# A change to a kernel

A Trainium2 kernel in raw Bass. Each change is traced through the code before it is run; then its result is given, and at the end why.

## The inputs

From the reference program:

~~~python
D_MODEL = 1024
BATCH = 1
SEQ = 2048
DEPTH = 1
DEC_BATCH = 1
DEC_SEQ = 64
PAST_LEN = 128
CHUNK = 64
MIX_WIDTH = D_MODEL
ATTN_WIDTH = MIX_WIDTH // 2
POOL_WIDTH = MIX_WIDTH - ATTN_WIDTH
HEAD_DIM = 64
N_HEADS = ATTN_WIDTH // HEAD_DIM
POOL_WINDOWS = (2, 4, 8, 16)
N_POOL_GROUPS = len(POOL_WINDOWS)
POOL_GROUP = POOL_WIDTH // N_POOL_GROUPS
POOL_HIST = max(POOL_WINDOWS) - 1
Q_BLOCK = 128
EPS = 1e-6
IN_COLS = 4 * ATTN_WIDTH + N_HEADS + 2 * POOL_WIDTH
kernel_name = "fox_pool_hybrid_stream_step"
_drawn_inputs = setup_inputs
def setup_inputs(seed: int = 0) -> dict:
    key = jax.random.key(seed)
    ks = jax.random.split(key, 20)
    f32 = jnp.float32
    D = D_MODEL
    nrm = lambda k, s: jax.random.normal(k, s, f32)
    return {
        "x_prompt": nrm(ks[0], (BATCH, SEQ, D)),
        "x_sample": nrm(ks[1], (DEC_BATCH, DEC_SEQ, D)),
        "c_prompt": nrm(ks[2], (BATCH, D)),
        "c_sample": nrm(ks[3], (DEC_BATCH, D)),
        "cache_k": nrm(ks[4], (DEPTH, DEC_BATCH, PAST_LEN, N_HEADS, HEAD_DIM)),
        "cache_v": nrm(ks[5], (DEPTH, DEC_BATCH, PAST_LEN, N_HEADS, HEAD_DIM)),
        "cache_logf": jax.nn.log_sigmoid(nrm(ks[6], (DEPTH, DEC_BATCH, PAST_LEN, N_HEADS)) + 2.0),
        "state_pool": nrm(ks[7], (DEPTH, DEC_BATCH, POOL_HIST, POOL_WIDTH)),
        "norm_g": 1.0 + 0.05 * nrm(ks[8], (DEPTH, D)),
        "w_ada": 0.3 * D ** -0.5 * nrm(ks[9], (DEPTH, D, 3 * D)),
        "b_ada": 0.02 * nrm(ks[10], (DEPTH, 3 * D)),
        "w_in": D ** -0.5 * nrm(ks[11], (DEPTH, D, IN_COLS)),
        "b_f": 0.1 * nrm(ks[12], (DEPTH, N_HEADS)),
        "w_pool": POOL_GROUP ** -0.5 * nrm(ks[13], (DEPTH, N_POOL_GROUPS, POOL_GROUP, POOL_GROUP)),
        "pool_scale": 1.0 + 0.1 * nrm(ks[14], (DEPTH, POOL_WIDTH)),
        "w_out": MIX_WIDTH ** -0.5 * nrm(ks[15], (DEPTH, MIX_WIDTH, D)),
        "final_g": 1.0 + 0.05 * nrm(ks[16], (D,)),
    }
def setup_inputs(seed=0):
    import zlib
    import numpy as np
    out = dict(_drawn_inputs(seed))
    spreads = {}
    factors = {'cache_k': 8.0, 'cache_v': 8.0, 'cache_logf': 8.0, 'state_pool': 8.0, 'pool_scale': 7.873}
    for name, (base, spread) in spreads.items():
        noise = np.random.default_rng([zlib.crc32(name.encode()), seed]).standard_normal(out[name].shape)
        drawn = base * np.exp(spread * noise) if base else spread * noise
        out[name] = __import__('jax').numpy.asarray(drawn.astype(out[name].dtype))
    for name, factor in factors.items():
        out[name] = (out[name] * factor).astype(out[name].dtype)
    return out
~~~

## The kernel

This version passes the check below. Parts that the changes do not touch are left out, as marked.

~~~python
from contextlib import ExitStack
import concourse.bass as bass
from concourse import mybir
F32 = mybir.dt.float32
F32R = mybir.dt.float32r
BF16 = mybir.dt.bfloat16
ALU = mybir.AluOpType
ACT = mybir.ActivationFunctionType
AX = mybir.AxisListType.X
P = 128
D = 1024
KT = D // P
SEQ = 2048
DEC = 64
PAST = 128
HEADS = 8
DH = 64
# ... lines 18 to 20 left out
HIST = 15
A = 512
T = SEQ + DEC
TC = T + PAST
NQ = SEQ // P
# ... lines 26 to 33 left out
ROW_CP, ROW_CS, ROW_G, ROW_B, ROW_PS, NROWS = 0, 8, 16, 24, 48, 52
class Scope(ExitStack):
    def __init__(self, nc, tag):
        super().__init__()
        self.nc, self.tag = nc, tag
    def sb(self, name, shape, dt=F32):
        return self.enter_context(self.nc.sbuf_tensor(f"{self.tag}_{name}", shape, dt))
    def ps(self, name, shape, dt=F32):
        return self.enter_context(self.nc.psum_tensor(f"{self.tag}_{name}", shape, dt))
    def sem(self, name):
        return self.enter_context(self.nc.semaphore(f"{self.tag}_{name}"))
def raw(x):
    return x.bitcast(F32)
class Tile:
    def __init__(self, n, kind, g):
        self.n, self.kind, self.g = n, kind, g
        base = {"K": COL_K, "Q": COL_Q, "U": COL_U, "PG": COL_PG, "AG": COL_AG}[kind]
        self.col = base + g * P
        self.split = kind in ("K", "Q")
class Chunk:
    def __init__(self, i, tile, c):
        self.i, self.tile, self.c = i, tile, c
        self.c0, self.n = CHUNKS[c]
class Use:
    def __init__(self, j, slots):
        self.j, self.slot, self.turn = j, j % slots, j // slots
TILE_ORDER = ([("K", 0), ("Q", 0)] + [(kind, g) for g in range(GROUPS) for kind in ("U", "PG")]
              + [(kind, g) for g in range(1, PAIRS) for kind in ("Q", "K")] + [("AG", g) for g in range(PAIRS)])
TILES = [Tile(n, kind, g) for n, (kind, g) in enumerate(TILE_ORDER)]
TILE_CHUNKS = [Chunk(NCH * t.n + c, t, c) for t in TILES for c in range(NCH)]
# ... lines 64 to 68 left out
ACC_RING, M_RING, F_RING, ROW_RING, HL_RING, D_RING = 5, 3, 2, 2, 2, 2
def project_events():
    ev = []
    pools = {("U", 2): [0], ("U", 4): [1], ("PG", 1): [2], ("PG", 2): [3], ("PG", 3): [4]}
    mixes = {("PG", 1): 0, ("PG", 2): 1, ("PG", 3): 2}
    for t in TILES:
        if t.n + 1 < len(TILES):
            ev.append(("weights", t.n + 1))
        for c in range(NCH):
            ch = TILE_CHUNKS[NCH * t.n + c]
            ev.append(("chunk", ch))
            prev = TILE_CHUNKS[ch.i - 1] if ch.i else None
# ... lines 81 to 85 left out
            late = TILES[t.n - 1].g if t.n and TILES[t.n - 1].kind == "PG" and c < 2 else None
# ... lines 87 to 102 left out
M_USES = uses(lambda kind, x: kind in ("cache", "state", "f_sum", "f_turn", "k_rows", "mix", "tails"), M_RING)
# ... lines 104 to 124 left out
ROW_USES = {key: Use(j, ROW_RING) for key, j in ROW_EV.items()}
# ... lines 126 to 128 left out
def stage_project(nc, io, keep, dram):
# ... lines 130 to 132 left out
    HALF = A // 2
    V_HALF = ((0, HALF + HEADS), (HALF + HEADS, VC))
    GATE_AT = 3
    with Scope(nc, "prj") as s:
# ... lines 137 to 141 left out
        st = s.sb("st", [P, 6, NT])
# ... lines 143 to 162 left out
        with Scope(nc, "til") as b:
# ... lines 164 to 171 left out
            row = [b.sb(f"row{n}", [P, 512]) for n in range(ROW_RING)]
# ... lines 173 to 183 left out
            sb_ = b.sb("sb", [P, HIST + 512])
# ... lines 185 to 213 left out
        cols, ident = keep["cols"], keep["ident"]
        rows = ah[0:NROWS, KT - 1, 528:528 + P]
# ... lines 216 to 221 left out
        pair = sc[:, :].rearrange("p (w k) -> p k w", w=2)
# ... lines 223 to 245 left out
        def u_pieces(c0, n):
            prompt = min(n, max(0, SEQ - c0))
            pieces = [(HIST + c0, 0, prompt)] if prompt else []
            return pieces + ([(U_DEC + HIST + c0 + prompt - SEQ, prompt, n - prompt)] if prompt < n else [])
        def k_blocks(ch):
            end = min(ch.n, SEQ - ch.c0)
            blocks = [(o, min(P, end - o)) for o in range(0, end, P)]
            return blocks + ([(end, ch.n - end)] if end < ch.n else [])
        def k_groups(ch):
            blocks = k_blocks(ch)
            whole = sum(1 for o, n in blocks if n == P)
            return [(0, P, whole)] + [(b, n, 1) for b, (o, n) in enumerate(blocks) if n < P]
        def k_dst(ch, b, n, count):
            off, _ = k_blocks(ch)[b]
# ... lines 260 to 269 left out
        def row_z(key):
            before = [k for k, v in ROW_USES.items() if v.j == ROW_USES[key].j - ROW_RING and k[0] == "z"]
# ... lines 272 to 304 left out
        def _(sp):
# ... lines 306 to 330 left out
            for kind, x in PROJECT_EVENTS:
# ... lines 332 to 368 left out
                elif kind == "z":
# ... lines 370 to 372 left out
                    for part, src in enumerate((ohi, olo)):
                        sp.dma_start(dram["z"][part, PAIRS + g, :, p0:p0 + w], raw(src[use.slot][:, 0:w])).then_inc(hl_out[use.slot], 16)
                elif kind == "tails":
# ... lines 376 to 378 left out
                    sp.dma_start(dst, row[use.slot][0:HIST, :]).then_inc(row_out[use.slot], 16)
# ... lines 380 to 382 left out
            for n in range(2):
                sp.wait_ge(hl_out[n], 32 * sum(1 for v in HL_USES.values() if v.slot == n))
                sp.wait_ge(of_out[n], 16 * sum(1 for k, v in F_USES.items() if v.slot == n and k not in ("cache", "state")
                                               and TILE_CHUNKS[k].tile.kind == "AG"))
                sp.wait_ge(row_out[n], 16 * sum(row_dmas(k) for k, v in ROW_USES.items() if v.slot == n))
        @block.gpsimd
        def _(pool):
# ... lines 390 to 405 left out
            for t in range(NT):
                n = rows_of(t)
                pool.wait_ge(hi_ok, t + 1)
                pool.tensor_tensor(hlo[:, :, t * P:t * P + n], hf[:, t % 2, :].rearrange("p (k c) -> p k c", k=KT)[:, :, 0:n],
                                   raw(hhi[:, :, t * P:t * P + n]), ALU.subtract).then_inc(lo_ok, 1)
            for t in TILES:
                pool.wait_ge(wt_hi, t.n + 1)
                pool.tensor_tensor(wlo[t.n % 2][:, :, :], wraw[:, :, :], raw(whi[t.n % 2][:, :, :]),
                                   ALU.subtract).then_inc(wt_lo, 1)
        @block.tensor
        def _(pe):
            def turn(t):
# ... lines 418 to 436 left out
            def value(t):
# ... lines 438 to 452 left out
            pe.transpose(ada[0][:, 0:NROWS], rows[:, :], ident[0:NROWS, 0:NROWS]).then_inc(turned, 1)
# ... lines 454 to 474 left out
            for kind, x in PROJECT_EVENTS:
                key = (kind, x.i if kind in ("chunk", "k_rows") else x)
                if key in M_USES and M_USES[key].j >= M_RING:
                    pe.wait_ge(m_free, M_USES[key].j - M_RING + 1)
                bank = mps[M_USES[key].slot] if key in M_USES else None
                if kind == "chunk":
# ... lines 481 to 483 left out
                    before = x.i - ACC_RING
                    if before in SPLIT_CHUNKS:
                        pe.wait_ge(free_d, SPLIT_CHUNKS.index(before) + 1)
                    elif before >= 0:
                        pe.wait_ge(free_a, PLAIN_CHUNKS.index(before) + 1)
# ... lines 489 to 521 left out
                elif kind == "k_rows":
                    pe.wait_ge(kf_ok, K_CHUNKS.index(x.i) + 1)
# ... lines 524 to 541 left out
        def _(act):
# ... lines 543 to 574 left out
            def values(t):
                n, b = rows_of(t), v_slot(t)
                if t >= 0:
                    src = vps[t % 2][0:n, :, 0:HALF]
                    act.wait_ge(v_full, t + 1)
                    if t >= 1:
                        act.wait_ge(v_out[b], 16 * (v_uses(t) - (b == 0)))
                    act.activation(v_full_of(t)[0:n], src, ACT.Copy).then_inc(vf_ok, 1)
                else:
                    act.wait_ge(cv_in, 16)
                    src = v_full_of(t)
                if t >= 1:
                    act.wait_ge(vs_out[b], 16 * v_uses(t))
                for d, x in zip(split_slots(t, True), heads(src)):
                    last = act.activation(d[0:n], x, ACT.Copy)
                last.then_inc(vhi_ok, 1)
# ... lines 591 to 603 left out
            act.activation(sc[:, :], cols[:, ROW_CP:ROW_CP + 2 * KT], ACT.Silu).then_inc(silu_ok, 1)
# ... lines 605 to 632 left out
            for kind, x in PROJECT_EVENTS:
                if kind == "weights":
                    weights(x)
                elif kind == "chunk":
                    t, src = x.tile, acc[x.i % ACC_RING][:, 0:x.n]
                    act.wait_ge(full, x.i + 1)
                    if t.kind in ("K", "AG"):
                        use = F_USES[x.i]
                        before = of_before(use)
                        if before in ("cache", "state"):
                            m_wait(act, m_done, (before, 0), 1)
                        elif before is not None and TILE_CHUNKS[before].tile.kind == "K":
                            m_wait(act, m_done, ("k_rows", before), 1)
# ... lines 646 to 657 left out
                    elif t.kind == "U":
                        if x.c == 0 and t.g >= 1:
                            act.wait_ge(d_ok, NP * t.g)
                        for to, a0, n in u_pieces(x.c0, x.n):
                            last = act.activation(u[:, to:to + n], src[:, a0:a0 + n], ACT.Copy)
                        last.then_inc(free_a, 1)
                    if t.split:
                        use = HL_USES[x.i]
                        if use.turn:
                            act.wait_ge(hl_out[use.slot], 32 * use.turn)
                        act.activation(ohi[use.slot][:, 0:x.n], src, ACT.Copy, scale=SCALE if t.kind == "Q" else 1.0).then_inc(split_hi, 1)
                elif kind == "cache":
                    use = HL_USES["cache"]
                    m_wait(act, m_done, ("cache", 0), 1)
                    if use.turn:
                        act.wait_ge(hl_out[use.slot], 32 * use.turn)
# ... lines 674 to 680 left out
                elif kind == "z":
                    use, w = HL_USES[x], PARTS[x[1]][1]
                    m_wait(act, m_free, ("mix", x), 1)
                    act.wait_ge(hl_out[use.slot], 32 * use.turn)
                    act.activation(ohi[use.slot][:, 0:w], row[ROW_USES["z", x].slot][:, 0:w], ACT.Copy).then_inc(z_hi, 1)
        @block.vector
        def _(dve):
            def stats(t):
# ... lines 689 to 691 left out
                dve.tensor_scalar(r[1], r[0], 1.0 / D, EPS, ALU.mult, ALU.add).then_inc(var, 1)
# ... lines 693 to 695 left out
                dve.tensor_scalar(r[4], r[3], r[3], r[1], ALU.mult, ALU.mult).then_inc(nr, 1)
                dve.wait_ge(nr, 3 * t + 1)
                dve.tensor_scalar(r[5], r[4], -0.5, 1.5, ALU.mult, ALU.add).then_inc(nr, 1)
                dve.wait_ge(nr, 3 * t + 2)
                dve.tensor_scalar(r[5], r[5], r[3], None, ALU.mult).then_inc(nr, 1)
            def modulate(t):
# ... lines 702 to 707 left out
                for k in range(KT):
                    dve.tensor_scalar(hf[:, t % 2, k * P:k * P + n], src[:, k * P:k * P + n],
                                      keep["scale"][:, k, which:which + 1], keep["shift"][:, k, which:which + 1],
                                      ALU.mult, ALU.add).then_inc(hf_ok, 1)
            def lows(t):
# ... lines 713 to 715 left out
                if t >= 0:
                    last = dve.tensor_tensor(fx[0:n, :, t], vps[t % 2][0:n, 0, HALF:HALF + HEADS], bfb[0:n, :], ALU.add)
                if t == NT - 1:
                    last.then_inc(f_step, 1)
                for d, x, hi in zip(split_slots(t, False), heads(src), split_slots(t, True)):
                    last = dve.tensor_tensor(d[0:n], x, raw(hi[0:n]), ALU.subtract)
                last.then_inc(vlo_ok, 1)
            def pool_part(g, p):
                i, (p0, w), win_n = g * NP + p, PARTS[p], WINDOWS[g]
                count = d_count[0]
                def step(ins):
# ... lines 727 to 730 left out
                dve.wait_ge(free_a, PLAIN_CHUNKS.index(NCH * tile_of["U", g] + chunk) + 1)
# ... lines 732 to 755 left out
                dve.tensor_tensor(dlo[i % D_RING][:, 0:w], d, raw(dhi[i % D_RING][:, 0:w]), ALU.subtract).then_inc(d_ok, 1)
# ... lines 757 to 759 left out
            dve.wait_ge(turned, 1)
            dve.tensor_copy(cols[:, :], ada[0][:, 0:NROWS]).then_inc(cols_ok, 1)
            dve.wait_ge(cols_ok, 1)
            dve.tensor_scalar(one_b[:, :], cols[:, ROW_B + KT:ROW_B + 2 * KT], 1.0, None, ALU.add).then_inc(ab, 1)
            stats(0)
            stats(1)
            for k in range(KT):
# ... lines 767 to 770 left out
                dve.tensor_tensor(vlo_w[:, k, :], vraw[:, k, :], raw(vhi_w[:, k, :]), ALU.subtract).then_inc(w_lo, 1)
# ... lines 772 to 783 left out
            dve.tensor_tensor(keep["scale"][:, :, :], keep["scale"][:, :, :],
                              cols[:, ROW_G:ROW_G + KT].unsqueeze(2).broadcast_to(wide), ALU.mult).then_inc(ab, 1)
# ... lines 786 to 804 left out
            def step(ins):
# ... lines 806 to 826 left out
            for h in range(HEADS):
                last = dve.tensor_tensor_scan(cum[:, 1:NQ, h], one[:, 0:NQ - 1], lf[:, 0:NQ - 1, h], 0.0, ALU.mult, ALU.add)
            last.then_inc(f_ok, 1)
            for kind, x in PROJECT_EVENTS:
                if kind == "chunk" and x.tile.split:
                    use = HL_USES[x.i]
                    dve.wait_ge(split_hi, SPLIT_CHUNKS.index(x.i) + 1)
                    dve.scalar_tensor_tensor(out=olo[use.slot][:, 0:x.n], in0=acc[x.i % ACC_RING][:, 0:x.n],
                                             scalar=SCALE if x.tile.kind == "Q" else 1.0, in1=raw(ohi[use.slot][:, 0:x.n]),
                                             op0=ALU.mult, op1=ALU.subtract).then_inc(free_d, 1)
                elif kind == "cache":
                    use = HL_USES["cache"]
                    dve.wait_ge(z_hi, 1)
                    dve.tensor_tensor(olo[use.slot][:, :], mps[M_USES["cache", 0].slot][:, :], raw(ohi[use.slot][:, :]),
                                      ALU.subtract).then_inc(m_free, 1)
# ... lines 842 to 848 left out
                elif kind == "f_turn":
                    bank = mps[M_USES["f_turn", 0].slot]
                    dve.wait_ge(f_hi, 2)
                    for n, ps in ((0, slice(0, P)), (1, slice(0, 2 * HEADS))):
                        src, hi = bank[ps, n * P:(n + 1) * P], raw(fhi[ps, n, :])
                        dve.tensor_scalar(fr[ps, 1, n, :], hi, -1.0, None, ALU.mult).then_inc(f_part, 1)
                        dve.tensor_tensor(fr[ps, 0, n, :], src, hi, ALU.subtract).then_inc(f_part, 1)
                        last = dve.scalar_tensor_tensor(out=fr[ps, 2, n, :], in0=src, scalar=-1.0, in1=hi, op0=ALU.mult, op1=ALU.add)
                        last.then_inc(m_free if n else f_part, 1)
                elif kind == "k_rows":
                    use, key = ROW_USES["k_rows", x.i], ("k_rows", x.i)
                    m_wait(dve, m_done, key, 1)
                    if row_free(key):
                        dve.wait_ge(row_out[use.slot], row_free(key))
                    if row_z(key):
                        dve.wait_ge(z_lo, row_z(key))
                    for b, n, count in k_groups(x):
                        bs = slice(b * P, (b + count) * P)
                        last = dve.tensor_copy(row[use.slot][0:n, bs], mps[M_USES[key].slot][0:n, bs])
                    last.then_inc(m_free, 1)
                elif kind == "pool":
                    if x == (0, 0):
# ... lines 871 to 875 left out
                        dve.tensor_tensor(wplo[:, :, :], wp, raw(wphi[:, :, :]), ALU.subtract).then_inc(wp_ok, 1)
                        dve.wait_ge(wp_ok, 2)
                    pool_part(*x)
                elif kind == "z":
                    g, p = x
                    (p0, w), key = PARTS[p], ("mix", x)
                    use, hl = ROW_USES["z", x], HL_USES[x]
                    zf = row[use.slot][:, 0:w]
                    chunk = NCH - 1 if p >= 3 else p
                    dve.wait_ge(free_a, PLAIN_CHUNKS.index(NCH * tile_of["PG", g] + chunk) + 1)
                    m_wait(dve, m_done, key, 1)
# ... lines 887 to 890 left out
                    dve.scalar_tensor_tensor(out=zf, in0=mps[M_USES[key].slot][:, 0:w], scalar=cols[:, ROW_PS + g:ROW_PS + g + 1],
                                             in1=gsc[:, p0:p0 + w], op0=ALU.mult, op1=ALU.mult).then_inc(m_free, 1)
                    dve.wait_ge(z_hi, 2 + g * NP + p)
                    dve.tensor_tensor(olo[hl.slot][:, 0:w], zf, raw(ohi[hl.slot][:, 0:w]), ALU.subtract).then_inc(z_lo, 1)
                elif kind == "tails":
                    use, key = ROW_USES["tails", x], ("tails", x)
                    m_wait(dve, m_done, key, 1)
                    if row_free(key):
                        dve.wait_ge(row_out[use.slot], row_free(key))
                    if row_z(key):
                        dve.wait_ge(z_lo, row_z(key))
                    dve.tensor_copy(row[use.slot][0:HIST, :], mps[M_USES[key].slot][0:HIST, :]).then_inc(m_free, 1)
class Step:
    def __init__(self, index, head, c):
        self.index, self.head, self.c = index, head, c
        self.pair, self.e = divmod(head, 2)
        self.blocks, self.pieces, self.units, self.outs = [], [], [], []
class Block:
    def __init__(self, step, row, m, q0, w0, k0, n, b, mask0, last):
        self.step, self.row, self.m, self.q0 = step, row, m, q0
        self.w0, self.k0, self.n, self.b = w0, k0, n, b
        self.mask0, self.last = mask0, last
class Piece:
    def __init__(self, step, row, m, part, w0, n):
        self.step, self.row, self.m, self.part, self.w0, self.n = step, row, m, part, w0, n
class Unit:
    def __init__(self, step, out, tile, w0, keys, q0, width, skip):
        self.step, self.out, self.tile, self.w0, self.keys = step, out, tile, w0, keys
        self.q0, self.width, self.skip, self.n = q0, width, skip, width - skip
        self.dec = tile >= NQ
        self.first = self.last = False
class Out:
    def __init__(self, step, q0, width):
        self.step, self.q0, self.width, self.cols = step, q0, width, slice(q0, q0 + width)
NR = NQ + 1
PIECE = 1024
ORDER = (3, 2, 1, 0)
STEPS = [Step(4 * h + n, h, c) for h in range(HEADS) for n, c in enumerate(ORDER)]
BLOCKS, PIECES, UNITS, OUTS = [], [], [], []
def put(table, own, item):
    item.i = len(table)
    table.append(item)
    own.append(item)
    return item
def plan(st):
    for row in range(4 * st.c + 3, 4 * st.c - 1, -1):
        keys = (row + 1) * P
        starts = list(range(0, keys, 512))
        for b, k in enumerate(starts):
            put(BLOCKS, st.blocks, Block(st, row, P, row * P, k, k, min(512, keys - k), b, (row % 4) * P, b == len(starts) - 1))
        for part, k in enumerate(range(0, keys, PIECE)):
            put(PIECES, st.pieces, Piece(st, row, P, part, k, min(PIECE, keys - k)))
    if st.c == 0:
        put(BLOCKS, st.blocks, Block(st, NQ, DEC, SEQ, 0, SEQ, DEC + PAST, 0, 0, True))
        put(PIECES, st.pieces, Piece(st, NQ, DEC, 0, 0, DEC + PAST))
    out = put(OUTS, st.outs, Out(st, 512 * st.c, 512))
    for kt in range(4 * st.c + 4):
        put(UNITS, st.units, Unit(st, out, kt, kt * P, P, 512 * st.c, 512, max(0, kt - 4 * st.c) * P))
    if st.c == 0:
        out = put(OUTS, st.outs, Out(st, SEQ, DEC))
        put(UNITS, st.units, Unit(st, out, NQ + 1, DEC, PAST, SEQ, DEC, 0))
        put(UNITS, st.units, Unit(st, out, NQ, 0, DEC, SEQ, DEC, 0))
    for n, u in enumerate(st.units):
        u.first = n == 0 or st.units[n - 1].out is not u.out
        u.last = n == len(st.units) - 1 or st.units[n + 1].out is not u.out
for _st in STEPS:
# ... lines 957 to 1020 stand in the diff
    with Scope(nc, "att") as s:
        qa = [s.sb(f"qa{e}", [P, T], F32R) for e in range(2)]
        qb = [s.sb(f"qb{e}", [KQ, T], F32R) for e in range(2)]
        ka = [s.sb(f"ka{e}", [P, TC], F32R) for e in range(2)]
        kb = [s.sb(f"kb{e}", [KQ, TC], F32R) for e in range(2)]
# ... lines 1026 to 1031 stand in the diff
        nm = s.sb("nm", [P, 2, NR])
        den = s.sb("den", [P, 2, NR, 2])
# ... lines 1034 to 1041 stand in the diff
        tps = [s.ps(f"tps{n}", [P, 512]) for n in range(T_RING)]
        ops = [s.ps(f"ops{n}", [P, 512]) for n in range(O_RING)]
# ... lines 1044 to 1052 stand in the diff
        block = s.enter_context(nc.Block())
        def halves(e):
            return (slice(0, DH), slice(DH, P)) if e == 0 else (slice(DH, P), slice(0, DH))
# ... lines 1056 to 1064 stand in the diff
            pair, e = divmod(h, 2)
            lo, hi = e * DH, (e + 1) * DH
            q, k = dram["q"], dram["k"]
            for dst, src in ((qa[e][0:DH, :], q[pair, 0, lo:hi, :]), (qa[e][DH:P, :], q[pair, 1, lo:hi, :]),
                             (ka[e][0:DH, :], k[pair, 0, lo:hi, :]), (ka[e][DH:P, :], k[pair, 0, lo:hi, :]),
                             (qb[e][0:DH, :], q[pair, 0, lo:hi, :]), (kb[e][0:DH, :], k[pair, 1, lo:hi, :]),
                             (qb[e][DH:KQ, 0:SEQ], dram["fqp"][:, h, :]), (qb[e][DH:KQ, SEQ:T], dram["fqd"][:, h, :]),
                             (kb[e][DH:KQ, 0:SEQ], dram["fkp"][:, h, :]), (kb[e][DH:KQ, SEQ:TC], dram["fkd"][:, h, :])):
                sp.dma_start(raw(dst), src).then_inc(qk_in[e], 16)
        def load_v(sp, h):
            e = h % 2
            v = dram["v"][:, :, bass.ts(h, P)]
            sp.dma_start(raw(vt[e][0:DEC, :, :]), v[:, 0:DEC].rearrange("t p c -> p t c")).then_inc(v_in[e], 16)
            for a, b in ((0, NQ), (NQ + 1, NQ + 2)):
                sp.dma_start(raw(vt[e][DEC:P, a:b, :]), v[a:b, DEC:P].rearrange("t p c -> p t c")).then_inc(v_in[e], 16)
        def recs(st):
            return 16 * (sum(len(x.outs) for x in STEPS[:st.index + 1] if x.e == st.e))
        def rec_out(sp, st):
            sp.wait_ge(rec_ok, st.index + 1)
            c, h, e = st.c, st.head, st.e
            sp.dma_start(dram["rden"][h, 512 * c:512 * c + 512].rearrange("(t p) -> p t", p=P),
                         rec[:, e, 4 * c:4 * c + 4], allow_slow_non_contiguous=True).then_inc(rd_out[e], 16)
            if c == 0:
                sp.dma_start(dram["rden"][h, SEQ:T].rearrange("(p t) -> p t", t=1), rec[0:DEC, e, NQ:NR]).then_inc(rd_out[e], 16)
        def gate_in(sp, st):
            sp.wait_ge(rd_out[0], 16 * NS * (st.pair + 1))
# ... lines 1091 to 1102 stand in the diff
                sp.wait_ge(g_lo, gates(out) + 1)
                for part, z in enumerate((zhi, zlo)):
                    sp.dma_start(dram["z"][part, st.pair, :, out.cols], raw(z[gates(out) % 2][:, 0:out.width])).then_inc(z_out[gates(out) % 2], 16)
        @block.sync
# ... lines 1107 to 1113 stand in the diff
                rec_out(sp, st)
                if st.e == 1:
                    gate_in(sp, st)
# ... lines 1117 to 1130 stand in the diff
        @block.tensor
        def _(pe):
            for kind, x in EVENTS:
# ... lines 1134 to 1140 stand in the diff
                    bank = sps[x.i % S_RING]
                    q, k = slice(x.q0, x.q0 + x.m), slice(x.k0, x.k0 + x.n)
                    pe.matmul(bank[0:x.m, 0:x.n], qa[e][:, q], ka[e][:, k], start=True, stop=False)
                    mm = pe.matmul(bank[0:x.m, 0:x.n], qb[e][:, q], kb[e][:, k], start=False, stop=not x.last)
                    if x.last:
                        mm = pe.matmul(bank[0:x.m, x.mask0:x.mask0 + x.m], keep["identb"][0:x.m, 0:x.m],
                                       keep["mask"][0:x.m, 0:x.m], start=False, stop=True)
                    mm.then_inc(s_full, 1)
                elif kind == "turn":
                    need = max(p.i for p in st.pieces if (p.row == NQ) == x.dec and p.w0 <= x.w0)
                    pe.wait_ge(exp_ok, need + 1)
                    if x.i >= T_RING:
                        pe.wait_ge(lo_ok, x.i - T_RING + 1)
                    bank = tps[x.i % T_RING]
                    if x.dec:
                        mm = pe.transpose(bank[0:x.keys, 0:DEC], weights(st, NQ)[:, x.w0:x.w0 + x.keys], keep["ident"][0:DEC, 0:DEC])
                    else:
                        for t in range(x.skip // P, 4):
                            mm = pe.transpose(bank[:, t * P:(t + 1) * P], weights(st, 4 * st.c + t)[:, x.w0:x.w0 + P],
                                              keep["ident"][:, :])
                    mm.then_inc(t_full, 1)
                elif kind == "value":
                    if x is STEPS[4 * h].units[0]:
                        pe.wait_ge(v_in[e], V * (h // 2 + 1))
                    if x.first and x.out.i >= O_RING:
                        pe.wait_ge(out_ok, x.out.i - O_RING + 1)
                    pe.wait_ge(lo_ok, x.i + 1)
                    bank = ops[x.out.i % O_RING]
                    b = x.i % W_RING
                    for part in (whi, wlo):
                        mm = pe.matmul(bank[:, x.skip:x.width], vt[e][0:x.keys, x.tile, :],
                                       part[b][0:x.keys, x.skip:x.width],
                                       start=(x.first and part is whi), stop=(x.last and part is wlo))
                    mm.then_inc(val_ok, 1)
        @block.scalar
        def _(act):
            for kind, x in EVENTS:
# ... lines 1178 to 1186 stand in the diff
                                   accum_out=den[0:x.m, e, x.row, x.part:x.part + 1]).then_inc(exp_ok, 1)
                elif kind == "turn":
                    act.wait_ge(t_full, x.i + 1)
                    if x.i >= W_RING:
                        act.wait_ge(val_ok, x.i - W_RING + 1)
                    act.activation(whi[x.i % W_RING][0:x.keys, x.skip:x.width], tps[x.i % T_RING][0:x.keys, x.skip:x.width],
                                   ACT.Copy).then_inc(hi_ok, 1)
                elif kind == "out":
                    b = x.i % O_RING
                    main, low = halves(e)
                    act.wait_ge(val_ok, st.units[-1].i + 1 if x is st.outs[-1] else st.units[-3].i + 1)
                    if x.i >= O_RING:
                        act.wait_ge(out_ok, x.i - O_RING + 1)
                    act.activation(tmp[main, b, 0:x.width], ops[b][low, 0:x.width], ACT.Copy).then_inc(low_out, 1)
        @block.vector
        def _(dve):
            rows = 0
            for kind, x in EVENTS:
                st = x.step if kind != "den" else x
# ... lines 1206 to 1213 stand in the diff
                elif kind == "row_max":
                    dve.wait_ge(s_free, x.i + 1)
                    dve.tensor_reduce(nm[0:x.m, e, x.row:x.row + 1], top[0:x.m, e, x.row, 0:x.b + 1], AX, ALU.max,
                                      negate=True).then_inc(row_ok, 1)
                elif kind == "low":
                    b = x.i % W_RING
                    dve.wait_ge(hi_ok, x.i + 1)
                    dve.tensor_tensor(wlo[b][0:x.keys, x.skip:x.width], tps[x.i % T_RING][0:x.keys, x.skip:x.width],
                                      raw(whi[b][0:x.keys, x.skip:x.width]), ALU.subtract).then_inc(lo_ok, 1)
                elif kind == "out":
                    b = x.i % O_RING
                    main, _ = halves(e)
                    dve.wait_ge(low_out, x.i + 1)
                    if st.pair >= 1:
                        dve.wait_ge(g_lo, gates(x) - NS + 1)
                    dve.tensor_tensor(att[main, x.cols], ops[b][main, 0:x.width], tmp[main, b, 0:x.width],
# ... lines 1230 to 1236 stand in the diff
                        dve.tensor_tensor(den[:, e, r, 0], den[:, e, r, 0], den[:, e, r, 1], ALU.add).then_inc(den_sum, 1)
                        dve.wait_ge(den_sum, 2 * x.head + ORDER.index(x.c) + 1)
                    if x.c == 0:
                        dve.reciprocal(rec[0:DEC, e, NQ:NR], den[0:DEC, e, NQ:NR, 0])
                    dve.reciprocal(rec[:, e, r], den[:, e, r, 0]).then_inc(rec_ok, 1)
        @block.gpsimd
        def _(pool):
            for out in OUTS:
                if out.step.e == 0:
                    continue
# ... lines 1247 to 1264 stand in the diff
        wraw = s.sb("wraw", [P, KT, D])
        whi = s.sb("whi", [P, KT, D], F32R)
        wlo = s.sb("wlo", [P, KT, D], F32R)
        zh = [s.sb(f"zh{n}", [P, KT, P], F32R) for n in range(2)]
        zl = [s.sb(f"zl{n}", [P, KT, P], F32R) for n in range(2)]
        x = s.sb("x", [P, 2, D])
        y = s.sb("y", [P, 2, D])
        o = s.sb("o", [P, 2, D])
        gate = s.sb("gate", [P, 2, D])
        fg = s.sb("fg", [P, D])
        st = s.sb("st", [P, 6, NT])
        acc = [s.ps(f"acc{n}", [P, D]) for n in range(2)]
        w_in = [s.sem(f"w_in{n}") for n in range(2)]
        w_hi, w_lo, g_in = (s.sem(n) for n in ("w_hi", "w_lo", "g_in"))
        z_in = [s.sem(f"z_in{n}") for n in range(2)]
        x_in = [s.sem(f"x_in{n}") for n in range(2)]
        y_out = [s.sem(f"y_out{n}") for n in range(2)]
        full, yg, yr, sq, var, rs, nr, o_ok = (s.sem(n) for n in ("full", "yg", "yr", "sq", "var", "rs", "nr", "o_ok"))
# ... lines 1283 to 1291 left out
        def _(sp):
            for t, n in enumerate(W):
# ... lines 1294 to 1297 left out
                sp.dma_start(raw(zh[b][:, :, 0:n]), dram["z"][0, :, :, c0:c0 + n].rearrange("k p c -> p k c")).then_inc(z_in[b], 16)
                sp.dma_start(raw(zl[b][:, :, 0:n]), dram["z"][1, :, :, c0:c0 + n].rearrange("k p c -> p k c")).then_inc(z_in[b], 16)
# ... lines 1300 to 1303 left out
        def _(pool):
            for which in range(2):
                pool.dma_start(gate[:, which, :], dram["gate"][which].partition_broadcast(P)).then_inc(g_in, 16)
            pool.dma_start(fg[:, :], io["final_g"].partition_broadcast(P)).then_inc(g_in, 16)
        @block.tensor
        def _(pe):
            for t, n in enumerate(W):
# ... lines 1311 to 1314 left out
                for k in range(KT):
                    if t == 0:
                        pe.wait_ge(w_lo, k + 1)
                    for m in range(2):
                        cols = slice(m * 512, (m + 1) * 512)
                        out = acc[b][0:n, cols]
                        pe.matmul(out, zh[b][:, k, 0:n], whi[:, k, cols], start=(k == 0), stop=False)
                        pe.matmul(out, zh[b][:, k, 0:n], wlo[:, k, cols], start=False, stop=False)
                        mm = pe.matmul(out, zl[b][:, k, 0:n], whi[:, k, cols], start=False, stop=(k == KT - 1))
                mm.then_inc(full, 1)
        @block.scalar
        def _(act):
# ... lines 1327 to 1334 left out
            for t, n in enumerate(W):
# ... lines 1336 to 1348 left out
        def _(dve):
            for k in range(KT):
                dve.wait_ge(w_hi, k + 1)
                dve.tensor_tensor(wlo[:, k, :], wraw[:, k, :], raw(whi[:, k, :]), ALU.subtract).then_inc(w_lo, 1)
            def finish(t):
# ... lines 1354 to 1356 left out
                dve.tensor_scalar(r[1], r[0], 1.0 / D, EPS, ALU.mult, ALU.add).then_inc(var, 1)
# ... lines 1358 to 1360 left out
                dve.tensor_scalar(r[4], r[3], r[3], r[1], ALU.mult, ALU.mult).then_inc(nr, 1)
                dve.wait_ge(nr, 3 * t + 1)
                dve.tensor_scalar(r[5], r[4], -0.5, 1.5, ALU.mult, ALU.add).then_inc(nr, 1)
                dve.wait_ge(nr, 3 * t + 2)
                dve.tensor_scalar(r[4], r[5], r[3], None, ALU.mult).then_inc(nr, 1)
                dve.wait_ge(nr, 3 * t + 3)
                dve.scalar_tensor_tensor(out=o[0:n, t % 2, :], in0=y[0:n, t % 2, :], scalar=r[4], in1=fg[0:n, :],
                                         op0=ALU.mult, op1=ALU.mult).then_inc(o_ok, 1)
            dve.wait_ge(g_in, 48)
            for t, n in enumerate(W):
# ... lines 1371 to 1375 left out
                for m in range(2):
                    cols = slice(m * 512, (m + 1) * 512)
                    dve.tensor_tensor(y[0:n, b, cols], acc[b][0:n, cols], gate[0:n, which, cols], ALU.mult).then_inc(yg, 1)
                dve.wait_ge(x_in[b], 16 * (t // 2 + 1))
                for m in range(2):
                    cols = slice(m * 512, (m + 1) * 512)
                    dve.wait_ge(yg, 2 * t + m + 1)
                    dve.tensor_tensor(y[0:n, b, cols], y[0:n, b, cols], x[0:n, b, cols], ALU.add).then_inc(yr, 1)
# ... lines 1384 to 1393 left out
_SCRATCH = {"v": [NQ + 2, P, HEADS * P], "k": [PAIRS, 2, P, TC], "q": [PAIRS, 2, P, T], "ag": [PAIRS, P, T],
            "fqp": [4, HEADS, SEQ], "fqd": [4, HEADS, DEC], "fkp": [4, HEADS, SEQ], "fkd": [4, HEADS, DEC + PAST],
            "gate": [2, D], "z": [2, KT, P, T], "rden": [HEADS, T]}
def build(nc, io):
    dram = {n: nc.dram_tensor(f"scratch_{n}", s, F32, kind="Internal").ap() for n, s in _SCRATCH.items()}
# ... lines 1399 to 1401 left out
            "cols": s.sb("cols", [P, NROWS]),
# ... lines 1403 to 1422 left out
~~~

## The check

Each version is built for the chip and then run in the instruction-level simulator with its race detector on. The run must end, and the outputs must be finite and agree with the reference within bounds. A version can fail by a data race, a semaphore race, a deadlock, NaN or inf, wrong values, a read of memory that it has not written, or a refusal by the build. The simulator fills memory that was never written with NaN and refuses most reads of bytes that still belong to an earlier tile.

## Change 1, to the kernel above

~~~diff
--- before.py
+++ after.py
@@ -957,64 +957,98 @@
     plan(_st)
 S_RING, T_RING, W_RING, O_RING = 3, 3, 4, 2
 LAG = 3
-def front_share(st, done, want):
-    ev = []
-    for blk in st.blocks[done:want]:
+LEAD = 1.12
+READY = {3: 4, 2: 2, 1: 4, 0: 2}
+class Front:
+    def __init__(self, st, row):
+        self.st, self.row = st, row
+        self.blocks = [b for b in st.blocks if b.row == row]
+        self.pieces = [p for p in st.pieces if p.row == row]
+        self.work = sum(b.n for b in self.blocks)
+        self.after = STEPS[st.index - READY[st.c]].units[-1].i if st.index >= READY[st.c] else -1
+        self.due = st.units[0].i
+def fronts_of(st):
+    rows = []
+    for b in st.blocks:
+        if b.row not in rows:
+            rows.append(b.row)
+    return [Front(st, row) for row in rows]
+def attention_events():
+    ev, late = [], []
+    vals = 0
+    waiting = sorted((f for st in STEPS for f in fronts_of(st)), key=lambda f: f.due)
+    open_rows = {st.index: len(fronts_of(st)) for st in STEPS}
+    current = []
+    def values(upto):
+        nonlocal vals
+        while vals < upto:
+            u = UNITS[vals]
+            ev.append(("value", u))
+            if u.last:
+                ev.append(("out", u.out))
+            vals += 1
+    def exps():
+        nonlocal late
+        for f in late:
+            ev.extend(("exp", p) for p in f.pieces)
+            open_rows[f.st.index] -= 1
+            if open_rows[f.st.index] == 0:
+                ev.append(("den", f.st))
+        late = []
+    def score(blk):
+        nonlocal current
         ev.append(("score", blk))
         if blk.last:
             ev.append(("row_max", blk))
+            late.append(current[0])
+            current = []
+    def next_block(turned):
+        nonlocal current
+        if not current:
+            ready = [f for f in waiting if f.after <= turned]
+            if not ready:
+                return None
+            waiting.remove(ready[0])
+            current = [ready[0], list(ready[0].blocks)]
+        return current[1].pop(0)
+    while waiting and waiting[0].st.index == 0:
+        for _ in range(len(waiting[0].blocks)):
+            score(next_block(-1))
+        if len(late) == 2:
+            late, keep_last = late[:1], late[1:]
+            exps()
+            late = keep_last
+    exps()
+    done, back = 0, 0
+    for u in UNITS:
+        ev.append(("turn", u))
+        exps()
+        back += u.n * u.keys // P
+        while (waiting or current) and done < LEAD * back:
+            blk = next_block(u.i)
+            if blk is None:
+                break
+            done += blk.n
+            score(blk)
+        nxt = UNITS[u.i + 1] if u.i + 1 < len(UNITS) else None
+        if u.i >= 1:
+            ev.append(("low", UNITS[u.i - 1]))
+        values(u.i - LAG + 1)
+        if nxt and nxt.step is not u.step:
+            while any(f.st is nxt.step for f in waiting) or (current and current[0].st is nxt.step):
+                blk = next_block(u.i)
+                done += blk.n
+                score(blk)
+            exps()
+    ev.append(("low", UNITS[-1]))
+    values(len(UNITS))
     return ev
-def exps_of(st, row):
-    return [("exp", p) for p in st.pieces if p.row == row]
-def attention_events():
-    ev = []
-    late = []
-    vals = 0
-    def values(upto):
-        nonlocal vals
-        out = []
-        while vals < upto:
-            u = UNITS[vals]
-            out.append(("value", u))
-            if u.last:
-                out.append(("out", u.out))
-            vals += 1
-        return out
-    def front(st, done, want):
-        nonlocal late
-        share = front_share(st, done, want)
-        ev.extend(late)
-        late = []
-        for kind, blk in share:
-            ev.append((kind, blk))
-            if kind == "row_max":
-                late += exps_of(st, blk.row)
-    first = STEPS[0]
-    for done in range(len(first.blocks)):
-        front(first, done, done + 1)
-    ev += late
-    late = []
-    ev.append(("den", first))
-    for i, st in enumerate(STEPS):
-        nxt = STEPS[i + 1] if i + 1 < len(STEPS) else None
-        done, total = 0, len(nxt.blocks) if nxt else 0
-        span = max(1, len(st.units) - 3)
-        for n, u in enumerate(st.units):
-            ev.append(("turn", u))
-            want = min(total, -(-total * (n + 1) // span))
-            if nxt:
-                front(nxt, done, want)
-            done = want
-            if u.i >= 1:
-                ev.append(("low", UNITS[u.i - 1]))
-            ev += values(u.i - LAG + 1)
-            if nxt and n == len(st.units) - 1:
-                ev += late
-                late = []
-                ev.append(("den", nxt))
-    ev.append(("low", UNITS[-1]))
-    return ev + values(len(UNITS))
 EVENTS = attention_events()
+for _n, _b in enumerate([x for kind, x in EVENTS if kind == "score"]):
+    _b.i = _n
+for _n, _p in enumerate([x for kind, x in EVENTS if kind == "exp"]):
+    _p.i = _n
+ROW_ORDER = [(x.step.index, x.row) for kind, x in EVENTS if kind == "row_max"]
 def stage_attend(nc, io, keep, dram):
     KQ = DH + 4
     NB, NU, NO = len(BLOCKS), len(UNITS), len(OUTS)
@@ -1026,6 +1060,7 @@
         vt = [s.sb(f"vt{e}", [P, NQ + 2, P], F32R) for e in range(2)]
         wx = s.sb("wx", [P, 4, 2048])
         wy = s.sb("wy", [P, 4, 1536])
+        wz = s.sb("wz", [P, 4, 1024])
         whi = [s.sb(f"whi{n}", [P, 512], F32R) for n in range(W_RING)]
         wlo = [s.sb(f"wlo{n}", [P, 512], F32R) for n in range(W_RING)]
         top = s.sb("top", [P, 2, NR, 4])
@@ -1034,8 +1069,8 @@
         rec = s.sb("rec", [P, 2, NR])
         tmp = s.sb("tmp", [P, 2, 512])
         att = s.sb("att", [P, T])
-        rb = s.sb("rb", [P, T])
-        ag = s.sb("ag", [P, T])
+        rb = [s.sb(f"rb{n}", [P, 512]) for n in range(2)]
+        ag = [s.sb(f"ag{n}", [P, 512]) for n in range(2)]
         zhi = [s.sb(f"zhi{n}", [P, 512], F32R) for n in range(2)]
         zlo = [s.sb(f"zlo{n}", [P, 512], F32R) for n in range(2)]
         sps = [s.ps(f"sps{n}", [P, 512]) for n in range(S_RING)]
@@ -1044,9 +1079,9 @@
         qk_in = [s.sem(f"qk_in{e}") for e in range(2)]
         v_in = [s.sem(f"v_in{e}") for e in range(2)]
         names = ("s_full", "s_free", "row_ok", "exp_ok", "t_full", "hi_ok", "lo_ok", "val_ok", "low_out", "out_ok",
-                 "den_sum", "rec_ok", "ag_in", "g_mul", "g_hi", "g_z", "g_lo")
+                 "den_sum", "rec_ok", "g_mul", "g_hi", "g_z", "g_lo")
         (s_full, s_free, row_ok, exp_ok, t_full, hi_ok, lo_ok, val_ok, low_out, out_ok,
-         den_sum, rec_ok, ag_in, g_mul, g_hi, g_z, g_lo) = (s.sem(n) for n in names)
+         den_sum, rec_ok, g_mul, g_hi, g_z, g_lo) = (s.sem(n) for n in names)
         rd_out, rb_in, z_out = ([s.sem(f"{n}{e}") for e in range(2)] for n in ("rd_out", "rb_in", "z_out"))
         QK, V = 16 * 10, 16 * 3
         NS = len(ORDER) + 1
@@ -1056,9 +1091,7 @@
         def weights(st, row):
             if row == NQ:
                 return wy[0:DEC, 0, 512:512 + DEC + PAST]
-            return (wx if st.c % 2 else wy)[:, row % 4, :]
-        def rows_done(st):
-            return sum(sum(b.last for b in x.blocks) for x in STEPS[:st.index + 1])
+            return {3: wx, 2: wy, 1: wz, 0: wy}[st.c][:, row % 4, :]
         def gates(out):
             return NS * out.step.pair + out.i % NS
         def load_qk(sp, h):
@@ -1091,12 +1124,11 @@
             sp.wait_ge(rd_out[1], recs(st))
             for out in st.outs:
                 n = gates(out)
-                if st.pair >= 1:
-                    sp.wait_ge(g_lo, n - NS + 1)
                 if n >= 2:
-                    sp.wait_ge(g_mul, n - 1)
+                    sp.wait_ge(g_lo, n - 1)
+                sp.dma_start(ag[n % 2][:, 0:out.width], dram["ag"][st.pair, :, out.cols]).then_inc(rb_in[n % 2], 16)
                 for e in range(2):
-                    sp.dma_start(rb[halves(e)[0], out.cols],
+                    sp.dma_start(rb[n % 2][halves(e)[0], 0:out.width],
                                  dram["rden"][2 * st.pair + e, out.cols].partition_broadcast(DH)).then_inc(rb_in[n % 2], 16)
         def gate_out(sp, st):
             for out in st.outs:
@@ -1107,7 +1139,6 @@
         def _(sp):
             load_qk(sp, 0)
             load_v(sp, 0)
-            sp.dma_start(ag[:, :], dram["ag"][0]).then_inc(ag_in, 16)
             load_qk(sp, 1)
             load_v(sp, 1)
             for st in STEPS:
@@ -1117,14 +1148,12 @@
                 prev = STEPS[st.index - 1] if st.index else None
                 if st.c == 3 and 1 <= st.head < HEADS - 1:
                     before = STEPS[st.index - 1]
-                    sp.wait_ge(s_full, before.blocks[-1].i + 1)
+                    sp.wait_ge(s_full, max(b.i for b in before.blocks) + 1)
                     load_qk(sp, st.head + 1)
                     sp.wait_ge(val_ok, before.units[-1].i + 1)
                     load_v(sp, st.head + 1)
                 if prev and prev.e == 1:
                     gate_out(sp, prev)
-                    if prev.c == 0:
-                        sp.dma_start(ag[:, :], dram["ag"][prev.pair + 1]).then_inc(ag_in, 16)
             gate_out(sp, STEPS[-1])
             for n in range(2):
                 sp.wait_ge(z_out[n], 32 * (NS * PAIRS // 2))
@@ -1134,7 +1163,7 @@
                 st = x.step if kind != "den" else x
                 h, e = st.head, st.e
                 if kind == "score":
-                    if x is STEPS[4 * h].blocks[0]:
+                    if x.i == min(b.i for b in STEPS[4 * h].blocks):
                         pe.wait_ge(qk_in[e], QK * (h // 2 + 1))
                     if x.i >= S_RING:
                         pe.wait_ge(s_free, x.i - S_RING + 1)
@@ -1178,9 +1207,8 @@
                 st = x.step if kind != "den" else x
                 e = st.e
                 if kind == "exp":
-                    act.wait_ge(row_ok, rows_done(st) - sum(b.last for b in st.blocks) + 1
-                                + [b.row for b in st.blocks if b.last].index(x.row))
-                    if x.i == st.pieces[0].i and st.index >= 8:
+                    act.wait_ge(row_ok, ROW_ORDER.index((st.index, x.row)) + 1)
+                    if x.i == min(p.i for p in st.pieces) and st.index >= 8:
                         act.wait_ge(rec_ok, st.index - 8 + 1)
                     w = weights(st, x.row)[0:x.m, x.w0:x.w0 + x.n]
                     act.activation(w, w, ACT.Exp, bias=nm[0:x.m, e, x.row:x.row + 1],
@@ -1206,8 +1234,8 @@
                 e = st.e
                 if kind == "score":
                     dve.wait_ge(s_full, x.i + 1)
-                    if x is st.blocks[0] and st.index >= 2:
-                        dve.wait_ge(t_full, STEPS[st.index - 2].units[-1].i + 1)
+                    if x.i == min(b.i for b in st.blocks) and st.index >= READY[st.c]:
+                        dve.wait_ge(t_full, STEPS[st.index - READY[st.c]].units[-1].i + 1)
                     dve.tensor_scalar(weights(st, x.row)[0:x.m, x.w0:x.w0 + x.n], sps[x.i % S_RING][0:x.m, 0:x.n],
                                       1.0, None, ALU.mult, ALU.max,
                                       accum_out=top[0:x.m, e, x.row, x.b:x.b + 1]).then_inc(s_free, 1)
@@ -1230,7 +1258,7 @@
                                       ALU.add).then_inc(out_ok, 1)
                 elif kind == "den":
                     r = slice(4 * x.c, 4 * x.c + 4)
-                    dve.wait_ge(exp_ok, x.pieces[-1].i + 1)
+                    dve.wait_ge(exp_ok, max(p.i for p in x.pieces) + 1)
                     if x.c == 3 and x.head >= 2:
                         dve.wait_ge(rd_out[e], 16 * NS * (x.head // 2))
                     if x.c >= 2:
@@ -1247,18 +1275,18 @@
                 pair, cols = out.step.pair, out.cols
                 n = gates(out)
                 hi, lo = zhi[n % 2][:, 0:out.width], zlo[n % 2][:, 0:out.width]
-                pool.wait_ge(ag_in, 16 * (pair + 1))
-                pool.wait_ge(rb_in[n % 2], 32 * (n // 2 + 1))
-                pool.tensor_tensor(ag[:, cols], ag[:, cols], rb[:, cols], ALU.mult).then_inc(g_mul, 1)
+                a, r = ag[n % 2][:, 0:out.width], rb[n % 2][:, 0:out.width]
+                pool.wait_ge(rb_in[n % 2], 48 * (n // 2 + 1))
+                pool.tensor_tensor(a, a, r, ALU.mult).then_inc(g_mul, 1)
                 pool.wait_ge(out_ok, out.i + 1)
                 pool.wait_ge(g_mul, n + 1)
                 if n >= 2:
                     pool.wait_ge(z_out[n % 2], 32 * (n // 2))
-                pool.tensor_tensor(hi, ag[:, cols], att[:, cols], ALU.mult).then_inc(g_hi, 1)
-                pool.tensor_tensor(rb[:, cols], ag[:, cols], att[:, cols], ALU.mult).then_inc(g_z, 1)
+                pool.tensor_tensor(hi, a, att[:, cols], ALU.mult).then_inc(g_hi, 1)
+                pool.tensor_tensor(r, a, att[:, cols], ALU.mult).then_inc(g_z, 1)
                 pool.wait_ge(g_hi, n + 1)
                 pool.wait_ge(g_z, n + 1)
-                pool.tensor_tensor(lo, rb[:, cols], raw(hi), ALU.subtract).then_inc(g_lo, 1)
+                pool.tensor_tensor(lo, r, raw(hi), ALU.subtract).then_inc(g_lo, 1)
 def stage_out(nc, io, keep, dram):
     NT = NQ + 1
     with Scope(nc, "fin") as s:
~~~

### Trace

1. The hunks in order.
- Event builder: `LEAD`, `READY`, `Front`, a work-driven `attention_events`, renumbered `_b.i` and `_p.i`, and `ROW_ORDER`.
- New buffer `wz`; `rb` and `ag` become two 512-column slots each.
- `ag_in` is dropped.
- `weights` maps c=3 to `wx`, c=2 and c=0 to `wy`, c=1 to `wz`; `rows_done` goes.
- `gate_in` waits on `g_lo` and loads `ag` into `rb_in`.
- SP drops two `ag` loads and waits `s_full` on a max.
- PE, ACT and DVE first-block and last-piece tests use min/max; DVE waits `t_full` by `READY`.
- Pool gate math uses slots, with a threshold of 48.

2. Space, bytes per partition: qa and qb 33792, ka and kb 35840, vt 18432, wx 32768, wy 24576, wz 16384, whi and wlo 16384, top/nm/den/rec 1088, tmp 4096, att 8448, rb and ag 8192, zhi and zlo 8192. The sum is 208192. The Trainium skill gives about 208 KiB usable, leaving about 4,600. `cols` takes 208, and ident, identb and mask, if 128 columns of fp32, take 1536. The full `keep` list is left out, but these fit.

3. Do the weight buffers survive reuse? c=3 rows reach 2048 columns, c=2 1536, c=1 1024, matching the shapes. Previous users: index 4h is preceded by 4h-4 on wx, 4h+1 by 4h-1 on wy, 4h+3 by 4h+1 on wy, 4h+2 by 4h-2 on wz. These distances 4, 2, 2, 4 equal `READY`. DVE waits `t_full` for that step's last unit before its first block. Closed.

4. Are q/k reloads safe with steps out of order? `load_qk(H+1)` waits for the last score of step 4(H-1)+3. That step becomes ready only after step 4(H-1)+1 has been turned, when c=3, 2, 1 of the head are already ready and sorted ahead of it. So c=0 is scored last within its head, and the max covers the head. Head H+2 cannot start before step 4(H+1) is turned, so the lead stays about one head. Closed.

5. Gate slots. `gate_in` for n waits `g_lo >= n-1`, so gate n-2 is finished before slot n%2 is overwritten. Three DMAs of 16 give 48 per use, and the next use of the slot is issued after gate n-2 consumed 48, so no count is filled early. `r` is reused as scratch after `g_mul >= n+1`, which means the first multiply completed. Pool waits for `g_hi` and `g_z` before `lo`. Operands are SBUF only, legal for Pool. Closed.

6. Does SP stall in a circle? `gate_in` of step 7 (n=3, 4) needs `g_lo >= 3`, hence step 6's output and `z_out` from `gate_out(4)`, issued earlier. Head 2's q/k were requested at step 4. No cycle appears.

7. Event order. `den` is emitted when `open_rows` of a step reaches 0. `rec_out` still waits `rec_ok >= st.index + 1`, a count that assumes dens come in step order. Can a later step finish before an earlier one? Score work per step is 7424, 5376, 3328, 1472 for c=3, 2, 1, 0; turn work is 7424, 5376, 3328, 1376, thus 17504 per head. `done` excludes step 0.

8. First trips. Step 0 turns: limit 1.12*7424 = 8315, covering step 1 and most of step 2. Step 1 turns: limit 14336; step 2 ends at 8704, then step 4 runs ahead of step 3 (step 3 needs step 1 turned), rows 15, 14, 13 to 14464. Step 3 then completes at 15936 before step 4's row 12 at 17600, so den 3 precedes den 4. During step 3's turns step 6 is ready and step 5 is not; the limit reaches only 19604, so rows 7 and 6 and a start on row 5 of step 6 are done. Step 5 (due earlier) then goes ahead of row 4 of step 6. Dens 5 and 6 keep order. Head 1 closes.

9. Middle trip, head 2. At the last unit of step 6, back = 35008-1376 = 33632 and the limit is 37668. Scores through step 7 total 27776, and step 8 brings 35200. Step 8 only needs step 4 turned, so it is complete. Step 9 has `after` at step 7's last unit; step 10 has `after` at step 6's last unit. So `ready[0]` is a front of step 10: row 7 to 36224, row 6 to 37120, row 5 to 37888.

10. Step 7, unit 0: back 34144, limit 38241, row 4's first block gives 38400. Unit 1: back 34528, limit 38671, the last 128 columns give 38528 and `row_max`. At unit 2 the turn is followed by `exps()`, `open_rows[10]` becomes 0 and `("den", STEPS[10])` is emitted. Step 9 is still unready, until the last unit of step 7. The order is dens 0 to 8, then 10, then 9.

11. Is another wait covering this? SP reaches `rec_out` for step 9 (head 2, e=0, c=2). `sp.wait_ge(rec_ok, 10)` is met by dens 0 to 8 plus 10. It then DMAs `rec[:, 0, 8:12]` to `rden`. The write `dve.reciprocal(rec[:, e, r], ...)` for step 9 is later on DVE.
- SP's earlier waits at step 8 include `val_ok` for step 7's last unit and `g_lo` for step 7's outputs. Values trail turns by three units, so those arrive early in step 8.
- Step 9 needs `done` of 38528+5376 = 43904, so its last block comes with back above 38700, past the middle of step 8.
- None of SP's printed waits includes den 9. The DMA read and the DVE write are unordered, and what is read is head 0's reciprocal of the same rows.

12. Remaining places. `den_sum` is bumped only for c=3 and c=2, whose order 4h, 4h+1, 4h+4 holds. `ROW_ORDER` matches DVE's `row_ok` order. `exp` needs `rec_ok` for index-8, a wide margin. `turn` takes the max of renumbered pieces, matching ACT's order.

13. Weighing. Space, ring reuse, gate slots and reloads close. The `rec_ok` count does not: den 10 stands in for den 9 by the static event list, and later heads have more lead, so it can recur. The forecast is an unordered access on `rec` between SP's DMA and DVE's reciprocal, flagged before the stale values reach a comparison.

Verdict before the run: it fails with a data race (chance of passing: 5 in 100).

### Result

The version failed with a data race.

~~~text
RaceCondition: Single-core race (core 0)
WRITE(att_rec) without proper synchronization with prior op READ(att_rec) that updates att_rd_out0 to 112, but this WRITE only waited on att_rd_out0 >= 80. The prior op is SDMA packets on HWDGE queue of SP (qSPDynamicHW) engines 0,1,2,3,4,5,6,7,8,9,10,11,12,13,14,15 (#365 on engine 0).
Prior Instruction I-6516 :  SP DMACopy wait:S[att_rec_ok]>=10 out=[dt.float32@scratch_rden_set+5248:[[1, 128], [128, 4], [1, 1]]] in=[dt.float32@att_rec_set+8:[[34, 128], [1, 4], [1, 1]]] queue=qSPDynamicHW mode=Copy oob_is_err=True cce_op=AluOpType.bypass single_packet=False ant_dge_precooked=True  update:S[att_rd_out0]+=16
Current Instruction I-12836 : DVE Reciprocal wait:S[att_den_sum]>=6 out=[dt.float32@att_rec_set+8:[[34, 128], [1, 4]]] in=[dt.float32@att_den_set+16:[[68, 128], [2, 4]]]  update:S[att_rec_ok]++1
~~~

## Trying a fix

Steps 10 and 11 found this: the SP DMA's `att_rec_ok` >= 10 counts den 10 in place of den 9, and the DVE reciprocal with `den_sum` >= 6 is den 9. Both `rec_ok` thresholds, SP's and ACT's, must follow the emitted den order.

~~~diff
--- before.py
+++ after.py
@@ -1050,4 +1050,5 @@
     _p.i = _n
 ROW_ORDER = [(x.step.index, x.row) for kind, x in EVENTS if kind == "row_max"]
+DEN_ORDER = [x.index for kind, x in EVENTS if kind == "den"]
 def stage_attend(nc, io, keep, dram):
     KQ = DH + 4
@@ -1114,5 +1115,5 @@
             return 16 * (sum(len(x.outs) for x in STEPS[:st.index + 1] if x.e == st.e))
         def rec_out(sp, st):
-            sp.wait_ge(rec_ok, st.index + 1)
+            sp.wait_ge(rec_ok, DEN_ORDER.index(st.index) + 1)
             c, h, e = st.c, st.head, st.e
             sp.dma_start(dram["rden"][h, 512 * c:512 * c + 512].rearrange("(t p) -> p t", p=P),
@@ -1210,5 +1211,5 @@
                     act.wait_ge(row_ok, ROW_ORDER.index((st.index, x.row)) + 1)
                     if x.i == min(p.i for p in st.pieces) and st.index >= 8:
-                        act.wait_ge(rec_ok, st.index - 8 + 1)
+                            act.wait_ge(rec_ok, DEN_ORDER.index(st.index - 8) + 1)
                     w = weights(st, x.row)[0:x.m, x.w0:x.w0 + x.n]
                     act.activation(w, w, ACT.Exp, bias=nm[0:x.m, e, x.row:x.row + 1],
~~~

Step 9 now waits for `rec_ok` >= 11, which includes its own reciprocal. The new risk is a circle through SP, but each den stands before its step's turns, and the q/k loads it needs were issued at an earlier step, so none appears. The c=3 den still waits on `rd_out` before any later reciprocal of that head. What remains is a second fault hidden behind the first, in gate slots or the reordered scores. Chance of passing: 86 in 100.

The patched version passed the check.

The run confirms that both `DEN_ORDER` thresholds build and pass and that no second fault or deadlock shows; the patched version was not run on a chip. The patch cures the fault and keeps the reordered events, giving up only an SP DMA issued before its own den. The ACT hunk was not tested alone. Its `row_ok` wait already follows the older den in DVE's order, so it corrects a threshold and adds no needed order.

## Why change 1 failed

The deciding rule is the code's: `rec_ok` is raised only by DVE, once per `den`, so a count names a position in DVE's event order and not a step index. Before the change the old builder appended `("den", nxt)` once per step, in order, so position and index agreed. A chip would be harmed too: nothing orders the DMA after the write, and an early one sends head 0's reciprocals (not run).

The trace in hindsight. The forecast was right, with the true cause. Steps 9 to 11 decided it: the counts 35200, 38528 and 38671 recount correctly, and the message names the predicted buffer, rows and wait.

Step 8, "Head 1 closes", is false: step 8's scores end at 33728, under the limit of 33797 at step 5's penultimate turn, while step 7 is ready only at the last turn. Den 8 therefore precedes den 7. Step 10, "dens 0 to 8, then 10, then 9", is false in the same way: the order is 6, 8, 7, 10, 9. The count of ten still holds. Step 7's read is ordered anyway: `gate_out` of step 5 waits on an output that DVE handles after den 7.

Step 2 guessed the left-out `keep` tiles. The failing version built and ran and the patched version passed, which settles the space doubt.

To carry over. When a change lets a producer's events be emitted out of index order, recheck every wait whose threshold is computed from the index, by listing the new event order around each point where an item becomes ready late.
